# Two-layer transformer trunk: sliding-window attention, forgetting attention, gated feed-forward

A Trainium2 kernel in raw Bass, and a series of changes to it. Each change is traced through the code, then its result is given.

The kernel runs two transformer layers over 1024 tokens, the first with sliding-window attention (`swa`, 4 units of 4 query heads) and the second with forgetting attention (`fox`, 16 units), each followed by a gated feed-forward. Matrix operands are split into a high and a low part, which the scalar and the vector engine produce, and the products of the parts are summed in PSUM. Attention is a software pipeline over steps `s`, eight per unit: the tensor engine runs `qk`, `transposes` and `pv`, the vector engine `scores`, `inverse` and the low splits, the scalar engine `exps` and the high splits, and the pool engine `norm_probs`. Scores alternate between two halves of `psum` (banks 0 to 3) and go to four `score` slots, transposes alternate between banks 4 and 5, and results between banks 6 and 7. Every order between engines comes from counting semaphores such as `qk_done`, `max_done`, `t_done`, `ph_done` and `t_free`, whose awaited values are computed from the unit and the step.

## The inputs

The reference program's inputs, by name, type and shape:

~~~text
x: float32 [1, 1024, 1024]
norm_mix: float32 [2, 1024]
norm_ffn: float32 [2, 1024]
swa_w_in: float32 [1, 1024, 1536]
swa_sinks: float32 [1, 16]
swa_w_out: float32 [1, 1024, 1024]
fox_w_in: float32 [1, 1024, 3088]
fox_f_bias: float32 [1, 16]
fox_w_out: float32 [1, 1024, 1024]
ffn_w_gate_up: float32 [2, 1024, 5632]
ffn_w_down: float32 [2, 2816, 1024]
norm_final: float32 [1024]
~~~

## The kernel

This version passes the check below. Parts that the changes do not touch are left out, as marked.

~~~python
import numpy as np
from contextlib import ExitStack
import concourse.bass as bass
from concourse import mybir
FP32 = mybir.dt.float32
F32R = mybir.dt.float32r
BF16 = mybir.dt.bfloat16
ALU = mybir.AluOpType
ACT = mybir.ActivationFunctionType
AX = mybir.AxisListType
P = 128
SEQ = 1024
D = 1024
KD = D // P
TT = SEQ // P
HALF = SEQ // 2
HD = 64
CHUNK = 64
SWA_Q, SWA_KV = 16, 4
GQ = SWA_Q // SWA_KV
FOX_H = 16
D_FF = 2816
FT = D_FF // P
FF_GROUPS = (8, 7, 7)
SWA_IN = (SWA_Q + 2 * SWA_KV) * HD // P
FOX_IN = 3 * FOX_H * HD // P
EPS = 1e-6
SCALE = HD ** -0.5
BIG = 1e30
def trunk(nc, x, norm_mix, norm_ffn, swa_w_in, swa_sinks, swa_w_out, fox_w_in, fox_f_bias, fox_w_out,
          w_gate_up, w_down, norm_final, rope, masks, out):
    ctx = ExitStack()
    with ctx:
        base = (nc.sbuf_base + 63) // 64 * 64
        def at(name, kib, shape, dt=FP32):
            return nc.alloc_sbuf_tensor_at(name, shape, dt, offset=base + int(kib * 1024))
# ... lines 37 to 79 left out
        def small(name, shape, dt=FP32):
            size = int(np.prod(shape[1:])) * (2 if dt == BF16 else 4)
            t = nc.alloc_sbuf_tensor_at(name, shape, dt, offset=base + small_at[0], align_bytes=8)
            small_at[0] += (size + 7) // 8 * 8
            assert base + small_at[0] <= nc.sbuf_usable_end
            return t
# ... lines 86 to 105 left out
        psum = nc.alloc_psum_tensor("psum", [P, 8 * HALF], FP32)
        bank = [psum[:, i * HALF:(i + 1) * HALF] for i in range(8)]
        x_scr = nc.dram_tensor("x_scr", [P, KD, SEQ], FP32).ap()
        swa_qkv = nc.dram_tensor("swa_qkv", [SWA_IN * P, SEQ], FP32).ap()
        fox_qkv = nc.dram_tensor("fox_qkv", [FOX_IN * P, SEQ], FP32).ap()
        cum_scr = nc.dram_tensor("cum_scr", [FOX_H, SEQ], FP32).ap()
        def sem(name):
            return ctx.enter_context(nc.semaphore(name))
# ... lines 114 to 163 left out
        C_END = C_F1 + 2 * FT + KD * len(FF_GROUPS)
        def wait(eng, s, value):
            if not (isinstance(value, int) and value <= 0):
                eng.wait_ge(s, value)
        def ff_phases(c0):
            c, t, found = c0, 0, []
            for n in FF_GROUPS:
                found.append((c, c + 2 * n, t, n))
                c, t = c + 2 * n + KD, t + n
            return found
        def half(h):
            return slice(h * HALF, (h + 1) * HALF)
        def apart(eng):
            eng.nop(nofuse=True)
        block = ctx.enter_context(nc.Block())
        class Attention:
            def __init__(self, name):
                self.fox = name == "fox"
                self.units = FOX_H if self.fox else SWA_KV
                self.qkv = fox_qkv if self.fox else swa_qkv
                for s in ("q_in", "k_in", "v_in",
                          "q_hi", "q_lo", "k_hi", "k_lo",
                          "qk_done",
                          "max_done",
                          "exp_done",
                          "sum_done",
                          "inv_done",
                          "norm_done",
                          "t_done",
                          "ph_done",
                          "t_free",
                          "pv_done",
                          "oh_done",
                          "o_free"):
                    setattr(self, s, sem(f"{name}_{s}"))
                self.fills = [1 if i < 4 else 2 for i in range(TT)] if self.fox else [2] * TT
                self.v_at = 4
                self.unit_fills = sum(self.fills) + 2
                self.groups = TT // 2 if self.fox else TT
            def fill(self, u, t):
                last_unit = isinstance(u, int) and u == self.units - 1
                return 2 + self.unit_fills * u + sum(self.fills[:t]) + (2 if t > self.v_at and not last_unit else 0)
            def v_fill(self, u):
                if isinstance(u, int) and u == 0:
                    return 0
                return 2 + self.unit_fills * (u - 1) + sum(self.fills[:self.v_at + 1])
        swa, fox = Attention("swa"), Attention("fox")
        cum_in = [sem(f"fox_cum_in{e}") for e in range(2)]
        swa_row = sem("swa_row")
        N_CONST = 9
        GATE_STEPS = 14
        def a_step(pi, s, last):
            if s < 2 * TT:
                return 2 * pi + s // TT, s // TT, s % TT
            return None if last else (2 * pi + 2, 0, s - 2 * TT)
        def a_done(a, pi, s, first):
            if s == 0:
                return None if first else (2 * pi - 1, 1, TT - 1, pi - 1)
            e, t = (s - 1) // TT, (s - 1) % TT
            if a.fox and t % 2 == 0:
                return None
            return 2 * pi + e, e, t, pi
        def cols(t, a, n=P):
            return t[:, a:a + n]
        def rows(e):
            return slice(e * HD, (e + 1) * HD)
        def fox_w(t):
            return (t + 1) * P
# ... lines 232 to 240 left out
        def _(sp):
            def load_w(c, p, src, n=KD):
                wait(sp, w_split, c - 1)
                sp.dma_start(w_raw[p][:, 0:n, :], src).then_inc(w_loaded[p], 16)
            def strip(view, m):
                return view[:, :, bass.ds(m * P, P)]
            def load_out_w(c0, view, i):
                for p in range(2):
                    load_w(c0 + 2 * i + p, p, strip(view, 2 * i + p))
            def load_unit(a, u, e):
                if a.fox:
                    wait(sp, a.q_lo, u)
                    for r in range(2):
                        sp.dma_start(q_raw[rows(r), :], a.qkv[bass.ds(u * HD, HD), :]).then_inc(a.q_in, 16)
                else:
                    for pr in range(2):
                        wait(sp, a.q_lo, 2 * u + pr)
                        sp.dma_start(q_raw[:, :], a.qkv[bass.ds((2 * u + pr) * P, P), :]).then_inc(a.q_in, 16)
                        if pr == 0:
                            load_kv(a, u, e)
# ... lines 261 to 264 left out
            def load_kv(a, u, e):
                heads_q = FOX_H if a.fox else SWA_Q
                wait(sp, a.k_lo, u)
                for r in range(2):
                    sp.dma_start(k_raw[rows(r), :], a.qkv[bass.ds((heads_q + u) * HD, HD), :]).then_inc(a.k_in, 16)
                if not (isinstance(u, int) and u == 0):
                    sp.wait_ge(a.t_done, a.v_fill(u - 1) + 2)
                for r in range(2):
                    sp.dma_start(v_raw[rows(r), :], a.qkv[bass.ds((heads_q + a.units + u) * HD, HD), :]).then_inc(a.v_in, 16)
# ... lines 274 to 307 left out
            for t in range(2, TT):
                sp.wait_ge(xin_t, t - 1)
                sp.dma_start(start_x[t % 2][:, :], x_view[t]).then_inc(xin_loaded[t % 2], 16)
            sp.dma_start(rope_cos[:, :], rope[0]).then_inc(rope_in, 16)
            sp.dma_start(rope_sin[:, :], rope[1]).then_inc(rope_in, 16)
            def swa_in_strip(c, p, rope_it):
                load_w(c + 2, p, strip(w_in_view["swa"], c + 2))
                if rope_it:
                    sp.wait_ge(evac_done, 2 * c + 2)
                    for b in range(4):
                        sp.dma_start(work_b[32 * b:32 * b + 32, :], work_a[32 * (b ^ 1):32 * (b ^ 1) + 32, :])\
                            .then_inc(swapped, 16)
# ... lines 320 to 333 left out
            sp.dma_start(wf_raw[:, :, :], w_in_view["fox"][:, :, f0:f0 + FOX_H]).then_inc(gate_in, 16)
            sp.dma_start(f_bias[:, :], fox_f_bias.rearrange("a h -> h a"), allow_slow_non_contiguous=True).then_inc(gate_in, 16)
            with sp.Fori(1, FOX_IN // 2) as i:
                for p in range(2):
# ... lines 338 to 346 left out
        def _(pool):
            nc.gpsimd.memset(ones[:, :], 1.0).then_inc(const_ready, 1)
            def norm_probs(a, u, e, t):
                n = TT * u + t
                sl = (TT * e + t) % 4
                pool.wait_ge(a.inv_done, n + 1)
                if a.fox:
                    w = fox_w(t)
                    s = score[sl][:, 0:w]
                    nc.gpsimd.tensor_tensor(s, s, inv_l[sl][:, 0:1].to_broadcast([P, w]), ALU.mult)\
                        .then_inc(a.norm_done, 1)
                else:
                    s = score[sl][:, :].rearrange("p (g w) -> p g w", g=GQ)
                    nc.gpsimd.tensor_tensor(s, s, inv_l[sl][:, :].unsqueeze(2).to_broadcast([P, GQ, 2 * P]),
                                            ALU.mult).then_inc(a.norm_done, 1)
            def pair_norms(a, pi, last):
                for s in range(2 * TT):
                    if ahead := a_step(pi, s + 1, last):
                        norm_probs(a, *ahead)
            def attention(a):
                norm_probs(a, 0, 0, 0)
                pair_norms(a, 0, False)
                if a.fox:
                    with pool.Fori(1, a.units // 2 - 1) as pi:
                        pair_norms(a, pi, False)
                pair_norms(a, a.units // 2 - 1, True)
            def sum_squares(c0, k):
                def pair(i, first):
                    for p in range(2):
                        for h in range(2):
# ... lines 377 to 387 left out
            def rope_cosine(c):
                pool.wait_ge(evac_done, 2 * c + 2)
                pool.wait_ge(swapped, 64 * (c + 1))
                nc.gpsimd.tensor_tensor(work_a[:, :], work_a[:, :], rope_cos[:, :], ALU.mult).then_inc(cos_done, 1)
            pool.wait_ge(rope_in, 32)
            with pool.Fori(0, SWA_IN - 2) as c:
                rope_cosine(c)
# ... lines 395 to 401 left out
        def _(act):
            def high(c, p):
                act.wait_ge(w_loaded[p], 8 * (c - p) + 16)
                wait(act, mm_done, 2 * c - 2)
                nc.scalar.activation(w_hi[p][:, :, :], w_raw[p][:, :, :], ACT.Copy).then_inc(w_high, 1)
            def norm_root(k):
                act.wait_ge(nat_done, k + 1)
                nc.scalar.activation(nat_y[:, :], bank[5][:, 0:TT], ACT.Sqrt, bias=eps_c[:, :], scale=1.0 / D)\
                    .then_inc(sd_done, 1)
            def norm_spread(k):
                for h in range(2):
                    act.wait_ge(bc_done, 2 * k + h + 1)
                    nc.scalar.activation(rstd[:, half(h)], bank[6 + h], ACT.Copy).then_inc(rstd_ready, 1)
            def store_strip(c, m, s, value, dst):
                act.wait_ge(s, value)
                act.dma_start(dst[bass.ds(m * P, P), :], work_c[:, :]).then_inc(qkv_stored, 16)
            def exps(a, u, e, t):
                n = TT * u + t
                sl = (TT * e + t) % 4
                act.wait_ge(a.max_done, n + 1)
                if a.fox:
                    s = score[sl][:, 0:fox_w(t)]
                    nc.scalar.activation(s, s, ACT.Exp, bias=neg_max[sl][:, 0:1], scale=-1.0,
                                         accum_out=psum_l[sl][:, 0:1]).then_inc(a.exp_done, 1)
                    return
                for g in range(GQ):
                    w0 = 0 if t else P
                    s = score[sl][:, g * 2 * P + w0:(g + 1) * 2 * P]
                    nc.scalar.activation(s, s, ACT.Exp, bias=neg_max[sl][:, g:g + 1], scale=-1.0,
                                         accum_out=psum_l[sl][:, g:g + 1])
                nc.scalar.activation(sink_e[sl][:, :], sink_e[sl][:, :], ACT.Exp).then_inc(a.exp_done, 1)
            def probs_high(a, u, e, t):
                g, par = (t // 2, t // 2 % 2) if a.fox else (t, t % 2)
                wait(act, a.pv_done, a.groups * u + g - 1)
                for j in range(a.fills[t]):
                    f = a.fill(u, t) + j
                    tb = bank[4 + (a.fill(e, t) + j) % 2]
                    act.wait_ge(a.t_done, f + 1)
                    nb = min(4, t + 1 - 4 * j)
                    if a.fox:
                        nc.scalar.activation(fox_p_hi[par][:, 4 * j:4 * j + nb, t % 2 * P:t % 2 * P + P],
                                             tb[:, 0:nb * P].rearrange("p (b q) -> p b q", q=P), ACT.Copy)\
                            .then_inc(a.ph_done, 1)
                    else:
                        nc.scalar.activation(swa_p_hi[par][:, j, :], tb, ACT.Copy).then_inc(a.ph_done, 1)
            def values_high(a, u, e):
                wait(act, a.pv_done, a.groups * (u - 1))
                for j in range(2):
                    act.wait_ge(a.t_done, a.v_fill(u) + j + 1)
                    nc.scalar.activation(v_hi[e][:, 4 * j:4 * j + 4, :],
                                         bank[4 + (a.v_fill(e) + j) % 2].rearrange("p (b q) -> p b q", q=P),
                                         ACT.Copy).then_inc(a.ph_done, 1)
            def query_high(a, u, e, pr=0):
                if a.fox:
                    act.wait_ge(a.q_in, 32 * (u + 1))
                    dst = fox_q_hi[e][:, :]
                else:
                    act.wait_ge(a.q_in, 16 * (2 * u + pr + 1))
                    dst = swa_q_hi[e][:, pr, :]
                wait(act, a.qk_done, TT * (u - 1))
                nc.scalar.activation(dst, q_raw[:, :], ACT.Copy, scale=-1.0).then_inc(a.q_hi, 1)
            def key_high(a, u, e):
                act.wait_ge(a.k_in, 32 * (u + 1))
                wait(act, a.qk_done, TT * (u - 1))
                dst = fox_k[e] if a.fox else swa_k_hi[e]
                nc.scalar.activation(dst[:, :], k_raw[:, :], ACT.Copy).then_inc(a.k_hi, 1)
            def result_high(a, u, e, t, pi):
                g = t // 2 if a.fox else t
                pb = bank[6 + g % 2]
                act.wait_ge(a.pv_done, a.groups * u + g + 1)
                if a.fox:
                    apart(act)
                    nc.scalar.activation(o_hi[rows(e), bass.ds(pi, 1), 2 * P * g:2 * P * (g + 1)],
                                         pb[rows(e), 0:2 * P].unsqueeze(1), ACT.Copy).then_inc(a.oh_done, 1)
                else:
                    for r in range(2):
                        last = nc.scalar.activation(
                            o_hi[rows(r), 2 * u:2 * u + 2, t * P:(t + 1) * P],
                            pb.rearrange("p (a b q) -> p a b q", a=2, b=2)[rows(r), :, r, :], ACT.Copy)
                    last.then_inc(a.oh_done, 1)
            def pair_act(a, pi, first, last):
                for s in range(2 * TT):
                    u, e, t = a_step(pi, s, last)
                    if ahead := a_step(pi, s + 1, last):
                        exps(a, *ahead)
                    probs_high(a, u, e, t)
                    if nxt := a_step(pi, (s // TT + 1) * TT, last):
                        if t == 1:
                            query_high(a, nxt[0], nxt[1])
                        if t == 2:
                            key_high(a, nxt[0], nxt[1])
                        if t == 3 and not a.fox:
                            query_high(a, nxt[0], nxt[1], 1)
                        if t == a.v_at:
                            values_high(a, nxt[0], nxt[1])
                    if done := a_done(a, pi, s, first):
                        result_high(a, *done)
                if last:
                    result_high(a, 2 * pi + 1, 1, TT - 1, pi)
            def attention(a):
                query_high(a, 0, 0)
                key_high(a, 0, 0)
                if not a.fox:
                    query_high(a, 0, 0, 1)
                values_high(a, 0, 0)
                exps(a, 0, 0, 0)
                pair_act(a, 0, True, False)
                if a.fox:
                    with act.Fori(1, a.units // 2 - 1) as pi:
                        pair_act(a, pi, False, False)
                pair_act(a, a.units // 2 - 1, False, True)
            def update(c0, k, store=False, final=False):
                def pair(i, ahead=True):
                    for p in range(2):
                        c = c0 + 2 * i + p
                        m = 2 * i + p
                        for h in range(2):
                            n = 16 * k + 4 * i + 2 * p + h
                            act.wait_ge(evac_done, 2 * c + h + 1)
                            apart(act)
                            xs = x_t[:, bass.ds(m, 1), half(h)]
                            dst = (x_fin if final else h_hi)[:, bass.ds(m, 1), half(h)]
                            nc.scalar.activation(dst, xs, ACT.Copy, scale=gains[:, k + 1, bass.ds(m, 1)])\
                                .then_inc(hi_done, 1)
                            wait(act, sq_used, n - 1)
                            apart(act)
                            nc.scalar.activation(sq[h][:, :].unsqueeze(1), xs, ACT.Square).then_inc(sq_done, 1)
                        if store:
                            act.dma_start(x_scr[:, bass.ds(m, 1), :], x_t[:, bass.ds(m, 1), :]).then_inc(x_stored, 16)
                        if ahead:
                            high(c + 2, p)
                pair(0)
# ... lines 534 to 540 left out
            def ffn(layer, c0, k):
                for gi, (cg, cd, t0, n) in enumerate(ff_phases(c0)):
                    def pair(j):
                        tile = FT * layer + t0 + j
                        for h in range(2):
                            act.wait_ge(evac_done, 2 * (cg + 2 * j) + h + 1)
                            nc.scalar.activation(work_a[:, half(h)], work_a[:, half(h)], ACT.Silu)\
                                .then_inc(silu_done, 1)
                        high(cg + 2 * j + 2, 0)
                        for h in range(2):
                            act.wait_ge(prod_done, 2 * tile + h + 1)
                            apart(act)
                            nc.scalar.activation(hid_hi[:, bass.ds(j, 1), half(h)], work_b[:, half(h)].unsqueeze(1),
                                                 ACT.Copy).then_inc(hid_hi_done, 1)
                        high(cg + 2 * j + 3, 1)
                    if gi == 0:
                        norm_root(k)
                        norm_spread(k)
# ... lines 559 to 569 left out
            act.dma_start(causal[:, :], masks[:, 3 * P:4 * P]).then_inc(const_in, 16)
            act.dma_start(gains[:, 1:2, :], norm_ffn[0:1].rearrange("a (k p) -> p a k", p=P), allow_slow_non_contiguous=True).then_inc(const_in, 16)
            act.dma_start(gains[:, 2:3, :], norm_mix[1:2].rearrange("a (k p) -> p a k", p=P), allow_slow_non_contiguous=True).then_inc(const_in, 16)
            act.dma_start(gains[:, 3:4, :], norm_ffn[1:2].rearrange("a (k p) -> p a k", p=P), allow_slow_non_contiguous=True).then_inc(const_in, 16)
            act.dma_start(gains[:, 4:5, :], norm_final.rearrange("(a k p) -> p a k", a=1, p=P), allow_slow_non_contiguous=True).then_inc(const_in, 16)
            act.dma_start(sinks[:, :], swa_sinks.to_broadcast([P, SWA_Q])).then_inc(const_in, 16)
            for t in range(TT):
# ... lines 577 to 592 left out
            def swa_rope_pair(i):
                for p in range(2):
                    c = 2 * i + p
                    high(c + 2, p)
                    store_strip(c, c, c_ready, c + 1, swa_qkv)
# ... lines 598 to 611 left out
            def fox_in_pair(i):
                for p in range(2):
                    m = 2 * i + p
                    c = C_A1 + m
                    high(c + 2, p)
                    store_strip(c, m, evac_done, 2 * c + 2, fox_qkv)
# ... lines 618 to 636 left out
        def _(dve):
            V = nc.vector
            def low(c, p):
                dve.wait_ge(w_high, c + 1)
                V.tensor_tensor(w_lo[p][:, :, :], w_raw[p][:, :, :], w_hi[p][:, :, :].bitcast(FP32), ALU.subtract)\
                    .then_inc(w_split, 1)
            newton_at = [0]
            def step(ins):
                newton_at[0] += 1
                ins.then_inc(newton, 1)
                dve.wait_ge(newton, newton_at[0])
            def norm_factor(k):
                dve.wait_ge(sd_done, k + 1)
                step(V.tensor_scalar(nat_v[:, :], bank[5][:, 0:TT], 1.0 / D, EPS, ALU.mult, ALU.add))
                step(V.reciprocal(nat_y[:, :], nat_y[:, :]))
                step(V.tensor_tensor(nat_t[:, :], nat_y[:, :], nat_y[:, :], ALU.mult))
                step(V.tensor_tensor(nat_t[:, :], nat_t[:, :], nat_v[:, :], ALU.mult))
                step(V.tensor_scalar(nat_t[:, :], nat_t[:, :], -0.5, 1.5, ALU.mult, ALU.add))
                step(V.tensor_tensor(nat_y[:, :], nat_y[:, :], nat_t[:, :], ALU.mult))
            def norm_diag(k):
                norm_factor(k)
                V.tensor_tensor(diag[:, :, :], ident[:, :].unsqueeze(1).to_broadcast([P, TT, P]),
                                nat_y[:, :].unsqueeze(2).to_broadcast([P, TT, P]), ALU.mult).then_inc(diag_done, 1)
            def scale_half(c, h, dst, src):
                dve.wait_ge(mm_done, 2 * c + h + 1)
                V.tensor_tensor(dst[:, half(h)], src, rstd[:, half(h)], ALU.mult).then_inc(evac_done, 1)
            def scores(a, u, e, t):
                n = TT * u + t
                sl = (TT * e + t) % 4
                ps = psum[:, t % 2 * SEQ:(t % 2 + 1) * SEQ]
                dve.wait_ge(a.qk_done, n + 1)
                if a.fox:
                    w = fox_w(t)
                    if t == 0:
                        dve.wait_ge(cum_in[e], 8 * (u - e) + 16)
                    apart(dve)
                    V.tensor_tensor_reduce(out=score[sl][:, 0:w], in0=ps[:, 0:w], in1=cum_all[e][:, 0:w],
                                           scale=SCALE, scalar=3.0e38, op0=ALU.add, op1=ALU.min,
                                           accum_out=neg_max[sl][:, 0:1]).then_inc(a.max_done, 1)
                    return
                if t == 0:
                    V.memset(score[sl][:, :].rearrange("p (g w) -> p g w", g=GQ)[:, :, 0:P], 0.0)
                w0 = 0 if t else P
                for g in range(GQ):
                    at0 = g % 2 * HALF + g // 2 * 2 * P
                    V.tensor_tensor_reduce(out=score[sl][:, g * 2 * P + w0:(g + 1) * 2 * P],
                                           in0=ps[:, at0 + w0:at0 + 2 * P],
                                           in1=band[:, :, :].rearrange("p a b -> p (a b)")[:, w0:2 * P],
                                           scale=SCALE, scalar=sinks[:, GQ * u + g:GQ * u + g + 1],
                                           op0=ALU.add, op1=ALU.min,
                                           accum_out=neg_max[sl][:, g:g + 1]).then_inc(swa_row, 1)
                dve.wait_ge(swa_row, GQ * (n + 1))
                V.tensor_tensor(sink_e[sl][:, :], neg_max[sl][:, :], sinks[:, GQ * u:GQ * (u + 1)], ALU.subtract)\
                    .then_inc(a.max_done, 1)
            def inverse(a, u, e, t):
                n = TT * u + t
                sl = (TT * e + t) % 4
                dve.wait_ge(a.exp_done, n + 1)
                if a.fox:
                    V.reciprocal(inv_l[sl][:, 0:1], psum_l[sl][:, 0:1]).then_inc(a.inv_done, 1)
                else:
                    V.tensor_tensor(psum_l[sl][:, :], psum_l[sl][:, :], sink_e[sl][:, :], ALU.add)\
                        .then_inc(a.sum_done, 1)
                    dve.wait_ge(a.sum_done, n + 1)
                    V.reciprocal(inv_l[sl][:, :], psum_l[sl][:, :]).then_inc(a.inv_done, 1)
            def probs_low(a, u, e, t):
                par = t // 2 % 2 if a.fox else t % 2
                for j in range(a.fills[t]):
                    f = a.fill(u, t) + j
                    tb = bank[4 + (a.fill(e, t) + j) % 2]
                    dve.wait_ge(a.ph_done, f + 1)
                    nb = min(4, t + 1 - 4 * j)
                    if a.fox:
                        at0 = (slice(None), slice(4 * j, 4 * j + nb), slice(t % 2 * P, t % 2 * P + P))
                        V.tensor_tensor(fox_p_lo[par][at0], tb[:, 0:nb * P].rearrange("p (b q) -> p b q", q=P),
                                        fox_p_hi[par][at0].bitcast(FP32), ALU.subtract).then_inc(a.t_free, 1)
                    else:
                        V.tensor_tensor(swa_p_lo[par][:, j, :], tb, swa_p_hi[par][:, j, :].bitcast(FP32),
                                        ALU.subtract).then_inc(a.t_free, 1)
            def values_low(a, u, e):
                for j in range(2):
                    dve.wait_ge(a.ph_done, a.v_fill(u) + j + 1)
                    at0 = (slice(None), slice(4 * j, 4 * j + 4), slice(None))
                    V.tensor_tensor(v_lo[e][at0], bank[4 + (a.v_fill(e) + j) % 2].rearrange("p (b q) -> p b q", q=P),
                                    v_hi[e][at0].bitcast(FP32), ALU.subtract).then_inc(a.t_free, 1)
            def query_low(a, u, e, pr=0):
                if a.fox:
                    dve.wait_ge(a.q_hi, u + 1)
                    hi, lo = fox_q_hi[e][:, :], fox_q_lo[e][:, :]
                else:
                    dve.wait_ge(a.q_hi, 2 * u + pr + 1)
                    hi, lo = swa_q_hi[e][:, pr, :], swa_q_lo[e][:, pr, :]
                V.scalar_tensor_tensor(out=lo, in0=q_raw[:, :], scalar=-1.0, in1=hi.bitcast(FP32),
                                       op0=ALU.mult, op1=ALU.subtract).then_inc(a.q_lo, 1)
            def key_low(a, u, e):
                dve.wait_ge(a.k_hi, u + 1)
                if a.fox:
                    k = fox_k[e][rows(1), :]
                    V.tensor_tensor(k, k_raw[rows(1), :], k.bitcast(FP32), ALU.subtract).then_inc(a.k_lo, 1)
                else:
                    V.tensor_tensor(swa_k_lo[e][:, :], k_raw[:, :], swa_k_hi[e][:, :].bitcast(FP32), ALU.subtract)\
                        .then_inc(a.k_lo, 1)
            def result_low(a, u, e, t, pi):
                g = t // 2 if a.fox else t
                pb = bank[6 + g % 2]
                dve.wait_ge(a.oh_done, a.groups * u + g + 1)
                if a.fox:
                    at0 = (rows(e), bass.ds(pi, 1), slice(2 * P * g, 2 * P * (g + 1)))
                    V.tensor_tensor(o_lo[at0], pb[rows(e), 0:2 * P].unsqueeze(1), o_hi[at0].bitcast(FP32),
                                    ALU.subtract).then_inc(a.o_free, 1)
                else:
                    for r in range(2):
                        at0 = (rows(r), slice(2 * u, 2 * u + 2), slice(t * P, (t + 1) * P))
                        last = V.tensor_tensor(o_lo[at0],
                                               pb.rearrange("p (a b q) -> p a b q", a=2, b=2)[rows(r), :, r, :],
                                               o_hi[at0].bitcast(FP32), ALU.subtract)
                    last.then_inc(a.o_free, 1)
            def pair_dve(a, pi, first, last):
                for s in range(2 * TT):
                    u, e, t = a_step(pi, s, last)
                    if ahead := a_step(pi, s + 2, last):
                        scores(a, *ahead)
                    if ahead := a_step(pi, s + 1, last):
                        inverse(a, *ahead)
                    probs_low(a, u, e, t)
                    if nxt := a_step(pi, (s // TT + 1) * TT, last):
                        if t == 1:
                            query_low(a, nxt[0], nxt[1])
                        if t == 2:
                            key_low(a, nxt[0], nxt[1])
                        if t == 3 and not a.fox:
                            query_low(a, nxt[0], nxt[1], 1)
                        if t == a.v_at:
                            values_low(a, nxt[0], nxt[1])
                    if done := a_done(a, pi, s, first):
                        result_low(a, *done)
                if last:
                    result_low(a, 2 * pi + 1, 1, TT - 1, pi)
            def attention(a):
                query_low(a, 0, 0)
                key_low(a, 0, 0)
                if not a.fox:
                    query_low(a, 0, 0, 1)
                values_low(a, 0, 0)
                scores(a, 0, 0, 0)
                scores(a, 0, 0, 1)
                inverse(a, 0, 0, 0)
                pair_dve(a, 0, True, False)
                if a.fox:
                    with dve.Fori(1, a.units // 2 - 1) as pi:
                        pair_dve(a, pi, False, False)
                pair_dve(a, a.units // 2 - 1, False, True)
            def update(c0, k, back=None, ahead_last=True, final=False, plain=False):
                def pair(i, ahead=True, back_sem=None):
                    if back_sem is not None:
                        dve.wait_ge(back_sem, 16)
# ... lines 793 to 877 left out
            def swa_rope_strip(c, p, first):
                if not first:
                    dve.wait_ge(c_ready, c)
                for h in range(2):
                    scale_half(c, h, work_a, bank[2 * p + h])
                low(c + 2, p)
                dve.wait_ge(swapped, 64 * (c + 1))
                if first:
                    dve.wait_ge(rope_in, 32)
                V.tensor_tensor(work_b[:, :], work_b[:, :], rope_sin[:, :], ALU.mult).then_inc(sin_done, 1)
                dve.wait_ge(sin_done, c + 1)
                dve.wait_ge(cos_done, c + 1)
                if not first:
                    dve.wait_ge(qkv_stored, 16 * c)
                V.tensor_tensor(work_c[:, :], work_a[:, :], work_b[:, :], ALU.add).then_inc(c_ready, 1)
# ... lines 893 to 911 left out
            def fox_in_strip(m, p):
                dve.wait_ge(qkv_stored, 16 * (SWA_IN + m))
                for h in range(2):
                    scale_half(C_A1 + m, h, work_c, bank[2 * p + h])
                low(C_A1 + m + 2, p)
            fox_in_strip(0, 0)
            fox_in_strip(1, 1)
            G = [g[:, :] for g in gate]
            gate_at = [0]
            def gate_step(ins):
                gate_at[0] += 1
                ins.then_inc(gate_v, 1)
                dve.wait_ge(gate_v, gate_at[0])
# ... lines 925 to 958 left out
        def _(pe):
            T = nc.tensor
# ... lines 961 to 983 left out
            def norm_bc(k):
                pe.wait_ge(diag_done, k_diag(k) + 1)
                for h in range(2):
                    T.matmul(bank[6 + h], ones[:, :], diag[:, 4 * h:4 * h + 4, :], start=True, stop=True)\
                        .then_inc(bc_done, 1)
            def k_diag(k):
                return k
            def linear(c0, pairs, n, mh, ml, ready=None, norm=None):
                def after0(h):
                    if norm is not None and h == 0:
                        norm_sums(norm)
                def after1(h):
                    if norm is not None and h == 0:
                        norm_bc(norm)
                chunk(c0, 0, n, mh, ml, ready, after0)
                chunk(c0 + 1, 1, n, mh, ml, None, after1)
            def linear_rest(c0, pairs, n, mh, ml, first=1):
                with pe.Fori(first, pairs) as i:
                    for p in range(2):
                        chunk(c0 + 2 * i + p, p, n, mh, ml)
            def h_wait(base):
                def ready(h, k):
                    pe.wait_ge(h_ready, base + 2 * k + h + 1)
                return ready
            def qk(a, u, e, t):
                n = TT * u + t
                slot = t % 2
                wait(pe, a.max_done, n - 1)
                if t == 0:
                    pe.wait_ge(a.q_lo, u + 1 if a.fox else 2 * u + 2)
                    pe.wait_ge(a.k_lo, u + 1)
                qs = slice(t * P, (t + 1) * P)
                if a.fox:
                    w = fox_w(t)
                    for cc in range(0, w, HALF):
                        ww = min(HALF, w - cc)
                        ps = bank[2 * slot + cc // HALF][:, 0:ww]
                        diagonal = cc + ww == w
                        T.matmul(ps, fox_q_hi[e][:, qs], fox_k[e][:, cc:cc + ww], start=True, stop=False)
                        last = T.matmul(ps, fox_q_lo[e][:, qs], fox_k[e][:, cc:cc + ww], start=False,
                                        stop=not diagonal)
                        if diagonal:
                            last = T.matmul(ps[:, ww - P:ww], ident_bf[:, :], causal_bf[:, :], start=False, stop=True)
                else:
                    k0 = (t - 1) * P if t else 0
                    w0 = 0 if t else P
                    for pr in range(2):
                        for n3, (qq, kk) in enumerate(((swa_q_hi, swa_k_hi), (swa_q_hi, swa_k_lo),
                                                       (swa_q_lo, swa_k_hi))):
                            for r in range(2):
                                last = T.matmul(bank[2 * slot + r][:, pr * 2 * P + w0:(pr + 1) * 2 * P],
                                                qq[e][rows(r), pr, qs], kk[e][rows(r), k0:(t + 1) * P],
                                                start=n3 == 0, stop=n3 == 2)
                last.then_inc(a.qk_done, 1)
            def transposes(a, u, e, t):
                n = TT * u + t
                sl = (TT * e + t) % 4
                pe.wait_ge(a.norm_done, n + 1)
                for j in range(a.fills[t]):
                    f = a.fill(u, t) + j
                    tb = bank[4 + (a.fill(e, t) + j) % 2]
                    wait(pe, a.t_free, f - 1)
                    nb = min(4, t + 1 - 4 * j) if a.fox else GQ
                    for b in range(nb):
                        at0 = (4 * j + b) * P if a.fox else b * 2 * P + j * P
                        last = T.transpose(tb[:, b * P:(b + 1) * P], score[sl][:, at0:at0 + P], ident[:, :])
                    last.then_inc(a.t_done, 1)
            def v_transposes(a, u, e):
                pe.wait_ge(a.v_in, 32 * (u + 1))
                for j in range(2):
                    f = a.v_fill(u) + j
                    tb = bank[4 + (a.v_fill(e) + j) % 2]
                    wait(pe, a.t_free, f - 1)
                    for b in range(4):
                        last = T.transpose(tb[:, b * P:(b + 1) * P], cols(v_raw, (4 * j + b) * P), ident[:, :])
                    last.then_inc(a.t_done, 1)
            def pv(a, u, e, t, pi):
                g, par = (t // 2, t // 2 % 2) if a.fox else (t, t % 2)
                pb = bank[6 + g % 2]
                pe.wait_ge(a.t_free, a.fill(u, t) + a.fills[t])
                wait(pe, a.o_free, a.groups * u + g - 1)
                if a.fox:
                    terms = [(k, k, slice(0 if k < t else P, 2 * P)) for k in range(t + 1)]
# ... lines 1067 to 1070 left out
                for i, (vt, pt, cs) in enumerate(terms):
                    T.matmul(pb[:, cs], v_hi[e][:, vt, :], ph[:, pt, cs], start=i == 0, stop=False)
                    T.matmul(pb[:, cs], v_hi[e][:, vt, :], pl[:, pt, cs], start=False, stop=False)
                    last = T.matmul(pb[:, cs], v_lo[e][:, vt, :], ph[:, pt, cs], start=False, stop=i == len(terms) - 1)
                last.then_inc(a.pv_done, 1)
            def pair_pe(a, pi, first, last):
                for s in range(2 * TT):
                    u, e, t = a_step(pi, s, last)
                    if ahead := a_step(pi, s + 2, last):
                        qk(a, *ahead)
                    transposes(a, u, e, t)
                    if t == a.v_at:
                        if nxt := a_step(pi, (s // TT + 1) * TT, last):
                            v_transposes(a, nxt[0], nxt[1])
                    if done := a_done(a, pi, s, first):
                        pv(a, *done)
                if last:
                    pv(a, 2 * pi + 1, 1, TT - 1, pi)
            def attention(a):
                pe.wait_ge(evac_done, 2 * (C_O1 if a.fox else C_O0))
                pe.wait_ge(rstd_ready, 6 if a.fox else 2)
                v_transposes(a, 0, 0)
                qk(a, 0, 0, 0)
                qk(a, 0, 0, 1)
                pair_pe(a, 0, True, False)
                if a.fox:
                    with pe.Fori(1, a.units // 2 - 1) as pi:
                        pair_pe(a, pi, False, False)
                pair_pe(a, a.units // 2 - 1, False, True)
            def out_projection(a, c0):
                pe.wait_ge(a.o_free, a.groups * a.units)
                linear(c0, KD // 2, KD, o_hi, o_lo)
                linear_rest(c0, KD // 2, KD, o_hi, o_lo)
# ... lines 1104 to 1110 left out
                    def hid_wait(h, kk, t0=t0):
                        pe.wait_ge(hid_ready, 2 * (FT * layer + t0 + kk) + h + 1)
                    linear(cd, KD // 2, n, hid_hi, hid_lo, hid_wait)
                    linear_rest(cd, KD // 2, n, hid_hi, hid_lo)
            pe.wait_ge(const_in, 16 * N_CONST)
            for t in range(TT):
                pe.wait_ge(xin_loaded[t % 2], 16 * (t // 2 + 1))
                if t >= 2:
                    pe.wait_ge(start_copy, 2 * (t - 2) + 1)
                for k in range(KD):
                    at0 = t % 2 * D + k * P
                    last = T.transpose(psum[:, at0:at0 + P], start_x[t % 2][:, k * P:(k + 1) * P], ident[:, :])
                last.then_inc(xin_t, 1)
            pe.wait_ge(start_copy, 2 * TT - 1)
            def start_wait(h, k):
                if k == 0:
                    pe.wait_ge(h_ready, 4 * h + 4)
            linear(C_A0, SWA_IN // 2, KD, h_hi, h_lo, start_wait, norm=0)
            linear_rest(C_A0, SWA_IN // 2, KD, h_hi, h_lo)
            attention(swa)
# ... lines 1131 to 1155 left out
_INS = ["x", "norm_mix", "norm_ffn", "swa_w_in", "swa_sinks", "swa_w_out", "fox_w_in", "fox_f_bias", "fox_w_out",
# ... lines 1157 to 1169 left out
def kernel(**inputs):
# ... lines 1171 to 1175 left out
    for name in _INS:
        a = np.ascontiguousarray(inputs[name])
        arrays[f"in_{name}"] = a
        args[name] = nc.dram_tensor(f"in_{name}", a.shape, mybir.dt.from_np(a.dtype), kind="ExternalInput").ap()
    for name, a in (("rope", rope), ("masks", masks)):
        arrays[f"in_{name}"] = a
        args[name] = nc.dram_tensor(f"in_{name}", a.shape, FP32, kind="ExternalInput").ap()
    out = nc.dram_tensor("out_0", (1, SEQ, D), FP32, kind="ExternalOutput").ap()
# ... lines 1184 to 1189 left out
~~~

## The check

Each version is built for the chip and then run in the instruction-level simulator with its race detector on. The run must end, and the outputs must be finite and agree with the reference within bounds. A version can fail by a data race (a PSUM bank conflict among them), a semaphore race, a deadlock, NaN or inf, wrong values, a read of memory that it has not written, or a refusal by the build. The simulator fills memory that was never written with NaN and refuses most reads of bytes that still belong to an earlier tile.

## Change 1, to the kernel above

~~~diff
--- before.py
+++ after.py
@@ -173,8 +173,6 @@
             return found
         def half(h):
             return slice(h * HALF, (h + 1) * HALF)
-        def apart(eng):
-            eng.nop(nofuse=True)
         block = ctx.enter_context(nc.Block())
         class Attention:
             def __init__(self, name):
@@ -201,8 +199,7 @@
                 self.unit_fills = sum(self.fills) + 2
                 self.groups = TT // 2 if self.fox else TT
             def fill(self, u, t):
-                last_unit = isinstance(u, int) and u == self.units - 1
-                return 2 + self.unit_fills * u + sum(self.fills[:t]) + (2 if t > self.v_at and not last_unit else 0)
+                return 2 + self.unit_fills * u + sum(self.fills[:t]) + (2 if t > self.v_at else 0)
             def v_fill(self, u):
                 if isinstance(u, int) and u == 0:
                     return 0
@@ -470,7 +467,6 @@
                 pb = bank[6 + g % 2]
                 act.wait_ge(a.pv_done, a.groups * u + g + 1)
                 if a.fox:
-                    apart(act)
                     nc.scalar.activation(o_hi[rows(e), bass.ds(pi, 1), 2 * P * g:2 * P * (g + 1)],
                                          pb[rows(e), 0:2 * P].unsqueeze(1), ACT.Copy).then_inc(a.oh_done, 1)
                 else:
@@ -518,13 +514,11 @@
                         for h in range(2):
                             n = 16 * k + 4 * i + 2 * p + h
                             act.wait_ge(evac_done, 2 * c + h + 1)
-                            apart(act)
                             xs = x_t[:, bass.ds(m, 1), half(h)]
                             dst = (x_fin if final else h_hi)[:, bass.ds(m, 1), half(h)]
                             nc.scalar.activation(dst, xs, ACT.Copy, scale=gains[:, k + 1, bass.ds(m, 1)])\
                                 .then_inc(hi_done, 1)
                             wait(act, sq_used, n - 1)
-                            apart(act)
                             nc.scalar.activation(sq[h][:, :].unsqueeze(1), xs, ACT.Square).then_inc(sq_done, 1)
                         if store:
                             act.dma_start(x_scr[:, bass.ds(m, 1), :], x_t[:, bass.ds(m, 1), :]).then_inc(x_stored, 16)
@@ -549,7 +543,6 @@
                         high(cg + 2 * j + 2, 0)
                         for h in range(2):
                             act.wait_ge(prod_done, 2 * tile + h + 1)
-                            apart(act)
                             nc.scalar.activation(hid_hi[:, bass.ds(j, 1), half(h)], work_b[:, half(h)].unsqueeze(1),
                                                  ACT.Copy).then_inc(hid_hi_done, 1)
                         high(cg + 2 * j + 3, 1)
@@ -669,7 +662,6 @@
                     w = fox_w(t)
                     if t == 0:
                         dve.wait_ge(cum_in[e], 8 * (u - e) + 16)
-                    apart(dve)
                     V.tensor_tensor_reduce(out=score[sl][:, 0:w], in0=ps[:, 0:w], in1=cum_all[e][:, 0:w],
                                            scale=SCALE, scalar=3.0e38, op0=ALU.add, op1=ALU.min,
                                            accum_out=neg_max[sl][:, 0:1]).then_inc(a.max_done, 1)
~~~

The change deletes `apart` and its five calls, and makes `fill` add two for every `t > self.v_at`, the last unit included. Two things are to be checked: whether each instruction that followed an `apart` call is still held by the wait before it, and whether `fill` in the last unit equals the number of `t_done`, `ph_done` and `t_free` increments that come earlier.

Each deleted call put `eng.nop(nofuse=True)` between a wait and the instruction behind it. The Trainium skill's page on PSUM says a nop runs on the sequencer and signals no completion, so it ordered no data. The waits on `a.pv_done`, `evac_done`, `sq_used`, `prod_done` and `a.qk_done` still stand on the same queues in front of the five instructions, which stay held.

For `swa`, `unit_fills` is 18 and unit 3 is the last, with no `v_transposes` at its `t == 4`. Before its step 5, eight value fills and 29 steps of two fills have run: 66. `fill(3, 5)` now gives 2 + 54 + 10 + 2 = 68.

At step 5 the first fill of `transposes` waits for `t_free` at 67, but 66 fills can free only 66. `probs_high` waits for `t_done` at 69 and sees 66; `probs_low` waits for `ph_done` at 69 and sees 66. The tensor engine needs the vector engine, that needs the scalar engine, and that needs the tensor engine. Unit 15 of `fox` has the same surplus, but `fox` starts only at `rstd_ready` 6, `swa` at 2.

Verdict: it deadlocks.

Result: the version deadlocked.

~~~text
DeadlockException: Deadlock detected!
simulate(): machine quiescent with 47 timeline(s) still parked — deadlock:
  core 0 I-1864: parked on SemWait { wait: SyncWait { sync_type: semaphore, id: 163, ant_name: Some("swa_t_done"), wait_mode: sem_ge_imm, wait_value: Some(69), wait_reg: None }, receive_overhead_ns: 8 }
  core 0 I-1866: parked on DeviceAcquire { device: Engine { engine: Activation, component: WAIT_STAGE }, role: OTHER, parts: DeviceParts { mask: 65535, mode: 0 } }
  core 0 I-1868: parked on DeviceAcquire { device: Engine { engine: Activation, component: WAIT_STAGE }, role: OTHER, parts: DeviceParts { mask: 65535, mode: 0 } }
  core 0 I-1869: parked on DeviceAcquire { device: Engine { engine: Activation, component: WAIT_STAGE }, role: OTHER, parts: DeviceParts { mask: 65535, mode: 0 } }
[cut]
~~~

## Change 2, to the kernel above

~~~diff
--- before.py
+++ after.py
@@ -754,17 +754,17 @@
             def pair_dve(a, pi, first, last):
                 for s in range(2 * TT):
                     u, e, t = a_step(pi, s, last)
+                    probs_low(a, u, e, t)
+                    if ahead := a_step(pi, s + 3, last):
+                        scores(a, *ahead)
                     if ahead := a_step(pi, s + 2, last):
-                        scores(a, *ahead)
-                    if ahead := a_step(pi, s + 1, last):
                         inverse(a, *ahead)
-                    probs_low(a, u, e, t)
                     if nxt := a_step(pi, (s // TT + 1) * TT, last):
+                        if t == 0:
+                            query_low(a, nxt[0], nxt[1])
                         if t == 1:
-                            query_low(a, nxt[0], nxt[1])
-                        if t == 2:
                             key_low(a, nxt[0], nxt[1])
-                        if t == 3 and not a.fox:
+                        if t == 2 and not a.fox:
                             query_low(a, nxt[0], nxt[1], 1)
                         if t == a.v_at:
                             values_low(a, nxt[0], nxt[1])
@@ -781,6 +781,8 @@
                 scores(a, 0, 0, 0)
                 scores(a, 0, 0, 1)
                 inverse(a, 0, 0, 0)
+                scores(a, 0, 0, 2)
+                inverse(a, 0, 0, 1)
                 pair_dve(a, 0, True, False)
                 if a.fox:
                     with dve.Fori(1, a.units // 2 - 1) as pi:
~~~

The change puts `probs_low` first in `pair_dve`, runs `scores` and `inverse` one step further ahead, and moves the low query and key splits one step earlier, on the vector engine only. Two things are to be checked: whether `qk_done`, `exp_done`, `q_hi` and `k_hi` can reach the awaited counts with the other engines unchanged, and whether the `score` slot of step `s + 3` is already transposed.

In step `s`, `scores` for `s + 3` needs the `qk` that heads step `s + 1` of `pair_pe`. Before it come `transposes` of `s`, `pv` of `s - 1` and, at `t == 4`, `v_transposes`. Up to step 4 of unit 0 of `swa` the first two need `t_free` up to `2s + 2`, the last 12. `probs_low` of `s`, now first, has made it `2s + 4`, which is 12 at step 4; from step 5 both counts are two higher. The `inverse`, the `o_free` and the `max_done` at `s + 2` that these calls and the `qk` need come from earlier vector steps.

`inverse` for `s + 2` needs the `exps` that heads scalar step `s + 1`; its `scores` ran one vector step earlier or before the loop. `query_low` at `t == 0` needs `query_high` at `t == 1`, behind `probs_high` of step 1. That needs `inverse` of step 1, issued before `pair_dve`, and `t_free` at 4, given by `probs_low` of step 0. The splits at `t == 1` and `t == 2` likewise need no vector call that stands later on the queue.

Step `s + 3` reuses the slot of `s - 1`. The `probs_low` of `s` in front of it waited for `ph_done`, hence `t_done`, of fills later than those of `s - 1`, so that slot has been transposed.

Verdict: it passes the check.

Result: the version passed the check.

## Change 3, on top of change 2

~~~diff
--- before.py
+++ after.py
@@ -361,10 +361,11 @@
                                             ALU.mult).then_inc(a.norm_done, 1)
             def pair_norms(a, pi, last):
                 for s in range(2 * TT):
-                    if ahead := a_step(pi, s + 1, last):
+                    if ahead := a_step(pi, s + 2, last):
                         norm_probs(a, *ahead)
             def attention(a):
                 norm_probs(a, 0, 0, 0)
+                norm_probs(a, 0, 0, 1)
                 pair_norms(a, 0, False)
                 if a.fox:
                     with pool.Fori(1, a.units // 2 - 1) as pi:
@@ -482,15 +483,15 @@
             def pair_act(a, pi, first, last):
                 for s in range(2 * TT):
                     u, e, t = a_step(pi, s, last)
-                    if ahead := a_step(pi, s + 1, last):
+                    if ahead := a_step(pi, s + 2, last):
                         exps(a, *ahead)
                     probs_high(a, u, e, t)
                     if nxt := a_step(pi, (s // TT + 1) * TT, last):
+                        if t == 0:
+                            query_high(a, nxt[0], nxt[1])
                         if t == 1:
-                            query_high(a, nxt[0], nxt[1])
-                        if t == 2:
                             key_high(a, nxt[0], nxt[1])
-                        if t == 3 and not a.fox:
+                        if t == 2 and not a.fox:
                             query_high(a, nxt[0], nxt[1], 1)
                         if t == a.v_at:
                             values_high(a, nxt[0], nxt[1])
@@ -505,6 +506,7 @@
                     query_high(a, 0, 0, 1)
                 values_high(a, 0, 0)
                 exps(a, 0, 0, 0)
+                exps(a, 0, 0, 1)
                 pair_act(a, 0, True, False)
                 if a.fox:
                     with act.Fori(1, a.units // 2 - 1) as pi:
@@ -754,11 +756,11 @@
             def pair_dve(a, pi, first, last):
                 for s in range(2 * TT):
                     u, e, t = a_step(pi, s, last)
-                    probs_low(a, u, e, t)
                     if ahead := a_step(pi, s + 3, last):
                         scores(a, *ahead)
                     if ahead := a_step(pi, s + 2, last):
                         inverse(a, *ahead)
+                    probs_low(a, u, e, t)
                     if nxt := a_step(pi, (s // TT + 1) * TT, last):
                         if t == 0:
                             query_low(a, nxt[0], nxt[1])
@@ -1078,7 +1080,7 @@
             def pair_pe(a, pi, first, last):
                 for s in range(2 * TT):
                     u, e, t = a_step(pi, s, last)
-                    if ahead := a_step(pi, s + 2, last):
+                    if ahead := a_step(pi, s + 3, last):
                         qk(a, *ahead)
                     transposes(a, u, e, t)
                     if t == a.v_at:
@@ -1094,6 +1096,7 @@
                 v_transposes(a, 0, 0)
                 qk(a, 0, 0, 0)
                 qk(a, 0, 0, 1)
+                qk(a, 0, 0, 2)
                 pair_pe(a, 0, True, False)
                 if a.fox:
                     with pe.Fori(1, a.units // 2 - 1) as pi:
~~~

The change moves `qk`, `exps`, `norm_probs` and the high query and key splits one step earlier and puts `probs_low` back after `scores` and `inverse`. Two things are to be checked: whether `qk` for step `s + 3` issues without waiting on the `probs_low` of step `s`, and whether the two score halves of `psum` and four `score` slots are free when rewritten.

`pair_pe` now issues `qk` for `s + 3` at the head of step `s`. Before it stand `transposes` of `s - 1` and `pv` of `s - 2`, which up to step 5 of unit 0 of `swa` need `t_free` up to `2s`, and `v_transposes` at step 4, which needs 12. `probs_low` of `s - 1` leaves `2s + 2`, so 12 before step 5; from step 6 both counts are two higher. That call precedes `scores` for `s + 3` on the vector queue, so `probs_low` of `s` is not needed. The `qk` of step 8, at step 5, needs `q_lo` at 4 and `k_lo` at 2, which vector steps 0 to 2 supply. `inverse` for `s + 2` needs the `exps` that heads scalar step `s`.

The half is chosen by `t % 2`, so `qk` for `s + 3` overwrites the scores of `s + 1`. `wait(pe, a.max_done, n - 1)` asks for `s + 2`, which `scores` of `s + 1` completes; in `swa` that increment follows the `swa_row` wait for all four rows.

The slot of `s + 3` is that of `s - 1`. `probs_low` of `s - 1` came earlier on the vector queue and waited through `ph_done` for `t_done` of its transposes, so the slot has been read.

Verdict: it passes the check.

Result: the version passed the check.
